# A change to a kernel

A Trainium2 kernel in raw Bass for eight cores. Each change is traced through the code before it is run; then its result is given, and at the end why.

## The inputs

From the reference program:

~~~python
D_MODEL = 1024
BATCH = 8
SEQ = 2048
DEPTH = 1
DEC_BATCH = 128
DEC_SEQ = 4
HG_HEADS = 4
HG_DK = 128
HG_DV = 128
HG_WIDTH = HG_HEADS * HG_DK
GDN_HEADS = 4
GDN_DK = 128
GDN_DV = 128
GDN_QK = GDN_HEADS * GDN_DK
GDN_V = GDN_HEADS * GDN_DV
CONV_W = 4
CONV_CH = 2 * GDN_QK + GDN_V
MEM_LEN = 256
MEM_HEADS = 4
MEM_HD = 128
MEM_WIDTH = MEM_HEADS * MEM_HD
N_BRANCH = 3
FF_RAW = -(-8 * D_MODEL // 3)
FFN_HIDDEN = -(-FF_RAW // 256) * 256
IN_WIDTH = 4 * HG_WIDTH + CONV_CH + GDN_V + 2 * GDN_HEADS + MEM_WIDTH + N_BRANCH * D_MODEL
CHUNK = 64
EPS = 1e-6
F32 = jnp.float32
def setup_inputs(seed: int = 0) -> dict:
    key = jax.random.key(seed)
    ks = iter(jax.random.split(key, 32))
    def nrm(shape, scale):
        return jax.random.normal(next(ks), shape, F32) * scale
    def gain(shape):
        return 1.0 + nrm(shape, 0.05)
    a_log = jnp.log(jax.random.uniform(next(ks), (DEPTH, GDN_HEADS), F32, 1.0, 16.0))
    dtv = jnp.exp(jax.random.uniform(next(ks), (DEPTH, GDN_HEADS), F32,
                                     math.log(1e-3), math.log(1e-1)))
    dt_bias = dtv + jnp.log(-jnp.expm1(-dtv))
    return {
        "x_prompt": nrm((BATCH, SEQ, D_MODEL), 1.0),
        "x_sample": nrm((DEC_BATCH, DEC_SEQ, D_MODEL), 1.0),
        "mem_prompt": nrm((BATCH, MEM_LEN, D_MODEL), 1.0),
        "cache_mem_k": nrm((DEPTH, DEC_BATCH, MEM_LEN, MEM_HEADS, MEM_HD), 1.0),
        "cache_mem_v": nrm((DEPTH, DEC_BATCH, MEM_LEN, MEM_HEADS, MEM_HD), 1.0),
        "state_hgrn": nrm((DEPTH, DEC_BATCH, HG_HEADS, HG_DK, HG_DV), 0.5),
        "state_gdn": nrm((DEPTH, DEC_BATCH, GDN_HEADS, GDN_DK, GDN_DV), 0.1),
        "state_gdn_conv": nrm((DEPTH, DEC_BATCH, CONV_W - 1, CONV_CH), 1.0),
        "hg_lb_logits": nrm((DEPTH + 1, HG_WIDTH), 0.5),
        "g_pre_mix": gain((DEPTH, D_MODEL)),
        "w_in": nrm((DEPTH, D_MODEL, IN_WIDTH), D_MODEL ** -0.5),
        "w_conv": nrm((DEPTH, CONV_W, CONV_CH), 0.5),
        "a_log": a_log,
        "dt_bias": dt_bias,
        "g_hg_out": gain((DEPTH, HG_WIDTH)),
        "g_gdn_out": gain((DEPTH, GDN_DV)),
        "g_mem": gain((DEPTH, D_MODEL)),
        "w_mem_kv": nrm((DEPTH, D_MODEL, 2 * MEM_WIDTH), D_MODEL ** -0.5),
        "w_br_hg": nrm((DEPTH, HG_WIDTH, D_MODEL), HG_WIDTH ** -0.5),
        "w_br_gdn": nrm((DEPTH, GDN_V, D_MODEL), GDN_V ** -0.5),
        "w_br_mem": nrm((DEPTH, MEM_WIDTH, D_MODEL), MEM_WIDTH ** -0.5),
        "w_out": nrm((DEPTH, D_MODEL, D_MODEL), D_MODEL ** -0.5),
        "g_post_mix": gain((DEPTH, D_MODEL)),
        "g_pre_ffn": gain((DEPTH, D_MODEL)),
        "w_ffn_in": nrm((DEPTH, D_MODEL, 2 * FFN_HIDDEN), D_MODEL ** -0.5),
        "w_ffn_out": nrm((DEPTH, FFN_HIDDEN, D_MODEL), FFN_HIDDEN ** -0.5),
        "g_post_ffn": gain((DEPTH, D_MODEL)),
    }
~~~

## The kernel

This version passes the check below. Parts that the changes do not touch are left out, as marked.

~~~python
import numpy as np
import ml_dtypes
import concourse.bass as bass
import concourse.mybir as mybir
from concourse.ap import AP
from concourse.bass_utils import run_bass_kernel_spmd
F32 = mybir.dt.float32
BF16 = mybir.dt.bfloat16
AF = mybir.ActivationFunctionType
ALU = mybir.AluOpType
NCORES = 8
D = 1024
# ... lines 13 to 15 left out
NTOK = SEQ + NS * TS
MEM = 256
# ... lines 18 to 21 left out
SB_TOP = 229344
class Sig:
# ... lines 24 to 29 left out
    def up(self, *key):
        self.n += self.step
        if self.filled:
            assert self.count[key] == self.n, (self.sem, key)
        else:
            assert key not in self.count, (self.sem, key)
            self.count[key] = self.n
        return self.sem, self.step
    def at(self, key):
        return self.count[key] if self.filled else 0
# ... lines 40 to 42 left out
    def then_inc(self, sem, step):
        return self
COUNTING = Counting()
class Eng:
# ... lines 47 to 52 left out
    def wait_ge(self, sig, *key):
        if sig is None:
            return
        value = sig.at(key)
        if self.h is None or value <= self.seen.get(id(sig), 0):
            return
        self.flush()
        self.last = (sig.sem, value)
        self.seen[id(sig)] = value
# ... lines 62 to 70 left out
    def dma(self, out, in_):
        if self.h is None:
            return COUNTING
        self.flush()
        return self.h.dma_start(out=out, in_=in_)
# ... lines 76 to 79 left out
    def tr(self, out, in_, ident):
# ... lines 81 to 83 left out
    def act(self, out, in_, func, **kw):
        if self.h is None:
            return COUNTING
        return self.go(self.h.activation(out=out, in_=in_, func=func, **kw))
# ... lines 88 to 91 left out
    def ts(self, out, in0, s1, s2, op0, op1=None):
        if self.h is None:
            return COUNTING
        if op1 is None:
            return self.go(self.h.tensor_scalar(out=out, in0=in0, scalar1=s1, scalar2=None, op0=op0))
        return self.go(self.h.tensor_scalar(out=out, in0=in0, scalar1=s1, scalar2=s2, op0=op0, op1=op1))
# ... lines 98 to 105 left out
    def memset(self, out, val):
        if self.h is None:
            return COUNTING
        return self.go(self.h.memset(out, val))
# ... lines 110 to 118 left out
    before = e.turn.get(bank, (None,))
    e.turn[bank] = (sig,) + key
    return before
class Place:
    def __init__(self, nc):
        self.nc = nc
        self.off = SB_BASE
        self.n = 0
    def at(self, name, shape, dtype, off):
        per = 2 if dtype == BF16 else 4
        for x in shape[1:]:
            per *= x
        assert off % 32 == 0 and off >= SB_BASE and off + per <= SB_TOP, (name, off, per)
        self.n += 1
        self.off = (off + per + 31) // 32 * 32
        return self.nc.alloc_sbuf_tensor_at("%s_%d" % (name, self.n), list(shape), dtype, offset=off)
    def new(self, name, shape, dtype):
        return self.at(name, shape, dtype, self.off)
# ... lines 137 to 203 left out
def build_program():
    nc = bass.Bass("TRN2", target_bir_lowering=False)
    A = Place(nc)
# ... lines 207 to 212 left out
    mem_prompt = din("mem_prompt", [MEM, D])
# ... lines 214 to 219 left out
    g_pre_mix = din("g_pre_mix", [D])
    w_hg = din("w_in_hgrn", [128, 8, 2048])
    w_gd = din("w_in_gdn", [128, 8, 2056])
    w_mq = din("w_in_mem", [128, 8, 512])
    w_gate = din("w_in_gates", [8, 128, 8, 3, 128])
# ... lines 225 to 229 left out
    g_mem = din("g_mem", [D])
    w_mem_kv = din("w_mem_kv", [128, 8, 1024])
    w_br_hg = din("w_br_hg", [128, 4, D])
    w_br_gdn = din("w_br_gdn", [128, 4, D])
    w_br_mem = din("w_br_mem", [128, 4, D])
# ... lines 235 to 242 left out
    lmask_d = din("lmasks", [128, 1024], BF16)
# ... lines 244 to 263 left out
    lmk = A.new("lmk", [128, 8, 128], BF16)
# ... lines 265 to 268 left out
    def C(name, rows=128):
        o, w = CONST_OFFS[name]
        return cst[0:rows, o:o + w]
    VROWS = [
        ("g_pre_mix", g_pre_mix.rearrange("(k p) -> k p", p=128), 8),
        ("g_mem", g_mem.rearrange("(k p) -> k p", p=128), 8),
# ... lines 275 to 290 left out
    assert col <= 128
    for i, name in enumerate(("lb", "oml", "tmp4", "halfoml", "fbias", "noml")):
        VC[name] = 128 + 4 * i
    def vc(name, k=0, n=1):
        c0 = VC[name] + k
        return vec[:, c0:c0 + n]
    k_cst = sig("consts_loaded", 16)
    k_lmk = sig("level_masks_loaded", 16)
    k_vrow = sig("vector_rows_loaded", 16)
# ... lines 300 to 312 stand in the diff
        e.wait_ge(*turn(e, 7, k_dve, "vec"))
        e.tr(PS[7][:, 0:128], vrow[:, :], C("ident")).then_inc(*k_pe.up("vec"))
    def act_consts(e):
        e.wait_ge(k_dve, "t4")
        e.act(vc("tmp4", 0, 4), vc("tmp4", 0, 4), AF.Exp).then_inc(*k_act.up("t4"))
    def dve_consts(e):
        e.memset(vrow[:, :], 0.0).then_inc(*k_dve.up("vrow0"))
        e.wait_ge(k_cst, "cst")
        e.copy(ident_bf[:, :], C("ident")).then_inc(*k_dve.up("ident"))
# ... lines 322 to 327 stand in the diff
        e.ts(vc("tmp4", 0, 4), vc("tmp4", 0, 4), 1.0, None, ALU.add).then_inc(*k_dve.up("t4p"))
        e.wait_ge(k_dve, "t4p")
        e.recip(vc("lb", 0, 4), vc("tmp4", 0, 4)).then_inc(*k_dve.up("lb"))
        e.wait_ge(k_dve, "lb")
        e.ts(vc("oml", 0, 4), vc("lb", 0, 4), -1.0, 1.0, ALU.mult, ALU.add).then_inc(*k_dve.up("oml"))
        e.wait_ge(k_dve, "oml")
        e.ts(vc("halfoml", 0, 4), vc("oml", 0, 4), 0.5, None, ALU.mult).then_inc(*k_dve.up("halfoml"))
        e.wait_ge(k_dve, "halfoml")
        e.tt(vc("fbias", 0, 4), vc("lb", 0, 4), vc("halfoml", 0, 4), ALU.add).then_inc(*k_dve.up("fbias"))
        e.ts(vc("noml", 0, 4), vc("halfoml", 0, 4), -1.0, None, ALU.mult).then_inc(*k_dve.up("vecs"))
    OFF_XNT = A.off
    OFF_OHG = OFF_XNT + 33792
    OFF_OGDN = OFF_OHG + 16896
    OFF_OMEM = OFF_OGDN + 16896
    OFF_MRG = OFF_OMEM + 16896
    OFF_MRG_END = OFF_MRG + 33792
    xnT = A.at("xnT", [128, 8, NTOK], BF16, OFF_XNT)
    ogdnT = A.at("ogdnT", [128, 4, NTOK], BF16, OFF_OHG)
    ohgT = A.at("ohgT", [128, 4, NTOK], BF16, OFF_OGDN)
    omemT = A.at("omemT", [128, 4, NTOK], BF16, OFF_OMEM)
    mrgT = A.at("mrgT", [128, 8, NTOK], BF16, OFF_MRG)
    def x_rows(ti):
# ... lines 350 to 352 left out
    def rows_of(ti):
        return 128 if ti < 16 else 64
    wa_ld = [sig("weights_a_k%d" % k, 16) for k in range(8)]
    wb_ld = [sig("weights_b_k%d" % k, 16) for k in range(8)]
    n_ld = [sig("norm_rows%d" % i, 16) for i in range(3)]
    n_pe = sig("norm_pe")
    n_act = sig("norm_act")
    n_dve = sig("norm_dve")
    class Norm:
        def __init__(self, tag, rows, ntiles, gname, dst, off):
            A.off = off
            self.tag, self.rows, self.ntiles, self.gname, self.dst = tag, rows, ntiles, gname, dst
            self.xb = [A.new("xt%d" % i, [128, D], F32) for i in range(3)]
            self.xs = [A.new("xs%d" % i, [128, D], BF16) for i in range(3)]
            self.junk = [A.new("junk%d" % i, [128, D], BF16) for i in range(3)]
            self.stat = A.new("stat", [128, 96], F32)
    def sp_norm(e, N):
# ... lines 370 to 376 stand in the diff
            rows = rows_of(ti)
            st = lambda c: N.stat[0:rows, c + ti:c + ti + 1]
            xt = N.xb[ti % 3]
            e.wait_ge(n_dve, N.tag, "stat0")
            e.wait_ge(n_ld[ti % 3], N.tag, ti)
            if ti >= 3:
                e.wait_ge(n_act, N.tag, "sq", ti - 3)
            e.act(N.junk[ti % 3][0:rows, :], xt[0:rows, :], AF.Square, accum_out=st(0)).then_inc(*n_act.up(N.tag, "sq", ti))
            yield
            e.wait_ge(n_act, N.tag, "sq", ti)
# ... lines 387 to 397 stand in the diff
        for ti in range(N.ntiles):
# ... lines 399 to 417 stand in the diff
    wqkv = A.new("wqkv", [128, 8, 1536], BF16)
    off_wz = A.off
    wz = A.new("wz", [128, 8, 520], BF16)
    OFF_WHG = A.off
    dgw = A.new("gdgw", [128, 48, 128], BF16)
    cext = A.new("gcext", [128, 12, 3 + WG], BF16)
    cact = A.new("gcact", [128, 8, WG], F32)
    gth = [A.new("gth%d" % i, [128, 2, WG], BF16) for i in range(2)]
    gsqb = A.new("gsq", [128, 8, WG], BF16)
# ... lines 427 to 432 stand in the diff
    PTb = [[A.new("gPT%d_%d" % (i, c), [128, 4, 128], BF16) for c in range(2)] for i in range(2)]
    Vb = [A.new("gVb%d" % c, [128, 4, 128], BF16) for c in range(2)]
    assert A.off - off_lev >= 16384
    off_lnv = A.off
    glnv = A.new("glnv", [128, 4, WG], F32)
    off_qn = A.off
# ... lines 439 to 453 left out
    off_NT = A.off
    NT = [[A.new("gNT%d_%d" % (i, c), [128, 4, 128], BF16) for c in range(2)] for i in range(2)]
    off_kbg = A.off
# ... lines 457 to 460 left out
    PTF = [A.new("gPTF%d" % c, [128, 4, 128], BF16) for c in range(2)]
# ... lines 462 to 473 left out
    whg = A.at("whg", [128, 8, 2048], BF16, OFF_WHG)
    cvs = A.at("gcvs", [128, 12, 64], F32, off_lnv)
    gS0q = [A.at("gS0_%d" % q, [128, 4, 4, 128], F32, off_wqkv + 8192 * q if q < 3 else off_wz) for q in range(4)]
    gS0bf = [A.at("gS0bf%d" % q, [128, 4, 4, 128], BF16, off_lev + 4096 * q) for q in range(4)]
    cmask = A.at("gcmask", [128, 16, 64], F32, off_qn)
    nwm = [A.at("gnwm%d" % i, [128, 4, 4, 64], BF16, off_NT + 2048 * i) for i in range(2)]
    vnm = [A.at("gvnm%d" % i, [64, 4, 4, 128], BF16, (off_lnv, off_kbg)[i]) for i in range(2)]
# ... lines 481 to 521 left out
    def pe_gdn(e):
# ... lines 523 to 529 left out
        def st_b(j):
            (tok0, W, TT, cs, is_s) = GW[j]
            e.wait_ge(n_dve, "x", "dst", 16)
# ... lines 533 to 541 left out
        def st_g(j):
# ... lines 543 to 546 left out
            for c in cs:
                ts = slice(c * TT, (c + 1) * TT)
# ... lines 549 to 565 left out
        def st_a(j):
            (tok0, W, TT, cs, is_s) = GW[j]
            def pair(p):
                ps = bank(g_act, "cx", j, p)
                for cc in range(2):
                    for k in range(8):
                        e.wait_ge(wa_ld[k], "gdn")
# ... lines 573 to 591 left out
            e.wait_ge(n_dve, "x", "dst", 16)
# ... lines 593 to 647 left out
        def st_l(j):
# ... lines 649 to 651 left out
            N = NT[j % 2]
# ... lines 653 to 776 left out
    def act_gdn(e):
# ... lines 778 to 882 left out
        def st_l(j):
# ... lines 884 to 886 left out
            for k in range(1, K):
                nxt = k % 2
                yield
                for c in cs:
# ... lines 891 to 894 left out
                    if k < K - 1:
                        dst = PTb[nxt][c]
                    else:
                        dst = PTF[c]
# ... lines 899 to 952 left out
    def dve_gdn(e):
# ... lines 954 to 1002 left out
        def st_a(j):
            (tok0, W, TT, cs, is_s) = GW[j]
            def act_in(p):
                dst = cact[:, 2 * p:2 * p + 2, 0:W] if p < 4 else vTb[:, 2 * p - 8:2 * p - 6, 0:W]
# ... lines 1007 to 1013 left out
                e.stt(dst, gth[p % 2][:, :, 0:W], 1.0, two(PS[gbk["cact", j, p]], W), ALU.add, ALU.mult).then_inc(*g_dve.up("cact", j, p))
# ... lines 1015 to 1092 left out
        def st_l(j):
# ... lines 1094 to 1096 left out
            e.wait_ge(k_lmk, "lmk")
# ... lines 1098 to 1113 left out
        def st_r(j):
# ... lines 1115 to 1120 left out
            if not is_s:
                for c in cs:
# ... lines 1123 to 1129 left out
                    else:
                        e.wait_ge(g_dve, "zs", j, 1)
                        e.ts(zsg[:, :, 0:W], zsg[:, :, 0:W], gghalf[:, 0:1], None, ALU.mult).then_inc(*g_dve.up("zsg", j))
# ... lines 1133 to 1141 left out
            else:
# ... lines 1143 to 1145 left out
                e.ts(zsg[:, :, 0:W], zsg[:, :, 0:W], gghalf[:, 0:1], None, ALU.mult).then_inc(*g_dve.up("zsg", j))
# ... lines 1147 to 1185 left out
        e.wait_ge(n_dve, "x", "dst", 16)
# ... lines 1187 to 1189 left out
        e.ts(gghalf[:, :], vc("g_gdn", 0, 1), 0.5, None, ALU.mult)
        e.memset(gS32[:, :, :], 0.0)
        e.memset(gSbf[:, :, :], 0.0).then_inc(*g_dve.up("S00"))
        e.wait_ge(g_act, "nA")
        e.ts(gnA[:, :], gnA[:, :], -1.0, None, ALU.mult).then_inc(*g_dve.up("nA"))
# ... lines 1195 to 1205 stand in the diff
            negm = C("negB_s", 64) if is_s else C("negG_p")
            nsm = C("nmaskBs_s", 64) if is_s else C("nmaskGs_p")
            negb = AP(negm.tensor, negm.offset, [list(negm.ap[0]), [0, 4], list(negm.ap[1])])
            nsb = AP(nsm.tensor, nsm.offset, [list(nsm.ap[0]), [0, 4], list(nsm.ap[1])])
            for c in cs:
                e.wait_ge(g_dve, "D1a", j, c)
                e.tt(D1[c][0:TT, :, 0:TT], D1[c][0:TT, :, 0:TT], negb, ALU.add).then_inc(*g_pool.up("D1", j, c))
            for k in range(3 * j, min(3 * j + 3, 22)):
                e.dma(w_ffn_in_h[k], w_ffn_in[k]).then_inc(*c_in.up(k))
                e.dma(w_ffn_out_h[k], w_ffn_out[128 * k:128 * k + 128, :]).then_inc(*c_out.up(k))
# ... lines 1216 to 1221 left out
        def st_p(j):
            (tok0, W, TT, cs, is_s) = GW[j]
            N = NT[j % 2]
            for c in cs:
                idb = AP(ident_bf, 0, [[128, TT], [0, 4], [1, TT]])
                e.wait_ge(g_dve, "NT", j, c)
                e.tt(N[c][0:TT, :, 0:TT], N[c][0:TT, :, 0:TT], idb, ALU.add).then_inc(*g_pool.up("NTI", j, c))
# ... lines 1229 to 1239 left out
        def st_l(j):
            if GW[j][4]:
                e.wait_ge(g_pe, "qs", 8, 1, 1)
                e.wait_ge(g_dve, "kn", 8)
                for k in range(8):
                    e.dma(whg[:, k, :], w_hg[:, k, :]).then_inc(*wb_ld[k].up("hgrn"))
# ... lines 1246 to 1249 left out
    def sp_gdn(e):
        e.wait_ge(g_act, "cvo", 7, 5)
        e.dma(o_conv_p, cvp[:, :, :]).then_inc(*g_cvo[0].up(7))
        e.wait_ge(g_act, "cvo", 8, 5)
        e.dma(o_conv_s, cvs[:, :, :]).then_inc(*g_cvo[1].up(8))
        e.wait_ge(g_pe, "ktr", 8)
        e.wait_ge(g_pe, "qk", 8, 0)
        e.dma(cmask[:, :, :], cmask_d).then_inc(*g_cm.up("cm"))
        for q in range(4):
            e.wait_ge(g_pe, "z", 8 if q == 3 else 7, 1)
            e.wait_ge(g_pe, "c", 8, 5)
            e.dma(gS0q[q][:, :, :, :], st_gdn_in[q]).then_inc(*g_s0[q].up(q))
        for q in range(4):
            e.wait_ge(g_dve, "S0u", 4 * q + 3)
            e.dma(o_gdn_s[q], gS0q[q][:, :, :, :]).then_inc(*g_s0o.up(q))
        e.wait_ge(g_dve, "S", 7, 1)
        e.dma(o_gdn_p, gS32[:, :, :]).then_inc(*g_so.up("S"))
    WH = 256
    A.off = OFF_OMEM
# ... lines 1269 to 1274 left out
    A.off = OFF_WHG_END
# ... lines 1276 to 1305 left out
        for n, (sti, ti) in enumerate(HTL):
# ... lines 1307 to 1426 left out
    def act_hgrn(e):
# ... lines 1428 to 1431 left out
        def stage_a(sti):
# ... lines 1433 to 1436 left out
            for ti in range(ntile):
                e.wait_ge(h_pe, "v", sti, ti)
                e.act(v_sb[0:TT, ti, :], bank()[0:TT, :], AF.Copy).then_inc(*h_act.up("v", sti, ti))
# ... lines 1440 to 1442 left out
            for h in range(4):
                e.wait_ge(h_pe, "f", sti, h)
                e.act(thf[:, h, 0:W], bank()[:, 0:W], AF.Tanh, scale=0.5).then_inc(*h_act.up("thf", sti, h))
            for h in range(4):
                e.wait_ge(h_pe, "g", sti, h)
                e.act(thg[:, h, 0:W], bank()[:, 0:W], AF.Tanh, scale=0.5).then_inc(*h_act.up("thg", sti, h))
            yield
            yield
            for h in range(4):
                e.wait_ge(h_dve, "kk", sti, h)
                e.act(thf[:, h, 0:W], thf[:, h, 0:W], AF.Ln, scale=vc("halfoml", h), bias=vc("fbias", h)).then_inc(*h_act.up("logf", sti, h))
            yield
            yield
            for h in range(4):
                e.wait_ge(h_dve, "G", sti, h)
                e.act(eG[:, h, 0:W], hG[:, h, 0:W], AF.Exp).then_inc(*h_act.up("eG", sti, h))
                e.act(thf[:, h, 0:W], hG[:, h, 0:W], AF.Exp, scale=-1.0).then_inc(*h_act.up("eNG", sti, h))
# ... lines 1460 to 1463 left out
        def stage_b1(n):
# ... lines 1465 to 1468 left out
            e.act(hktok_2[n % 2][0:TT, :, :], PSB[4][0:TT, 0:512].rearrange("p (h d) -> p h d", h=4), AF.Copy).then_inc(*h_act.up("ktok", n))
            yield
            yield
        def stage_b2(n):
            sti, ti = HTL[n]
            (tok0, W, ntile, TT, is_s) = HSTS[sti]
            if not is_s:
                for b in range(2):
                    e.wait_ge(h_dve, "Sm", n, b)
                    e.act(hSbf[:, :, :], hS32[:, :, :], AF.Copy).then_inc(*h_act.up("Sbf", n, b))
                    yield
                e.wait_ge(h_pe, "o", n)
            else:
                for grp in range(4):
# ... lines 1483 to 1485 left out
                    e.act(hS0bf[:, :, :, :], hS0[:, :, :, :], AF.Copy).then_inc(*h_act.up("S0bf", grp))
# ... lines 1487 to 1491 left out
            if n > 0:
                e.wait_ge(h_act, "rstd", n - 1)
            e.act(hlnv[:, 0:nn], PS[2][:, 0:nn], AF.Ln, scale=1.0 / 128, bias=EPS).then_inc(*h_act.up("ln", n))
# ... lines 1495 to 1497 left out
            e.act(hrstd[:, 0:nn], hlnv[:, 0:nn], AF.Exp, scale=-0.5).then_inc(*h_act.up("rstd", n))
# ... lines 1499 to 1501 left out
    def dve_hgrn(e):
# ... lines 1503 to 1506 left out
        def stage_a(sti):
# ... lines 1508 to 1515 left out
            for h in range(4):
# ... lines 1517 to 1519 left out
                e.ts(thg[:, h, 0:W], thg[:, h, 0:W], hghalf[:, h:h + 1], None, ALU.mult).then_inc(*h_dve.up("sg", sti, h))
            yield
            for h in range(4):
                e.wait_ge(h_act, "thf", sti, h)
                e.ts(hkk[:, h, 0:W], thf[:, h, 0:W], vc("noml", h), vc("halfoml", h), ALU.mult, ALU.add).then_inc(*h_dve.up("kk", sti, h))
# ... lines 1525 to 1546 left out
        def stage_b2(n):
# ... lines 1548 to 1584 left out
            e.wait_ge(h_act, "rstd", n)
# ... lines 1586 to 1592 left out
        e.ts(hghalf[:, :], vc("g_hg", 0, 4), 0.5, None, ALU.mult).then_inc(*h_dve.up("ghalf"))
# ... lines 1594 to 1608 left out
    def sp_hgrn(e):
        gdn_done(e)
        for grp in range(4):
            i0 = 4 * grp
            if grp > 0:
                e.wait_ge(h_s0o, grp - 1)
            e.dma(hS0[:, :, :, :], st_hg_in[grp]).then_inc(*h_s0.up(grp))
            e.wait_ge(h_dve, "S0u", grp, 3)
            e.dma(o_hg_s[grp], hS0[:, :, :, :]).then_inc(*h_s0o.up(grp))
# ... lines 1618 to 1632 stand in the diff
    qTs = A.new("mqTs", [128, 4, 64], BF16)
    ETs = A.new("mETs", [128, 2, 4, 64], BF16)
    off_kc = A.off
# ... lines 1636 to 1641 stand in the diff
    m_kc = sig("mem_cache_loaded", 16)
    m_kvo = [sig("mem_%s_stored" % s, 16) for s in "kv"]
    MSTS = [(512 * i, h) for i in range(4) for h in range(4)]
    def hgrn_done(e):
        e.wait_ge(h_dve, "o", 16)
        e.wait_ge(h_act, "rstd", 16)
# ... lines 1648 to 1651 left out
    def pe_mem(e):
        pe_norm(e, NM)
        for h in range(4):
            e.wait_ge(*turn(e, h % 2, m_act, "KT", h))
            e.wait_ge(n_dve, "m", "dst", 1)
            for k in range(8):
                e.wait_ge(wa_ld[k], "kv")
                m = e.mm(PS[h % 2][:, 0:MEM], wkv[:, k, h * 128:(h + 1) * 128], memnT[:, k, :], start=(k == 0), stop=(k == 7))
            m.then_inc(*m_pe.up("KT", h))
        for mt in range(2):
            for kv in range(2):
                e.wait_ge(*turn(e, 2 + kv, m_act, "kvo", mt, kv))
                for k in range(8):
                    m = e.mm(PS[2 + kv][:, :], memnT[:, k, mt * 128:(mt + 1) * 128], wkv[:, k, kv * 512:(kv + 1) * 512], start=(k == 0), stop=(k == 7))
                m.then_inc(*m_pe.up("kvo", mt, kv))
        for n, (tok0, h) in enumerate(MSTS):
            par = n % 2
            e.wait_ge(*turn(e, par, m_act, "q", n))
            for k in range(8):
                e.wait_ge(wb_ld[k], "mq")
                m = e.mm(PS[par][:, :], wq[:, k, h * 128:(h + 1) * 128], xnT[:, k, tok0:tok0 + 512], start=(k == 0), stop=(k == 7))
            m.then_inc(*m_pe.up("q", n))
            for c in range(2):
                e.wait_ge(*turn(e, 2 + c, m_act, "E", n, c))
                e.wait_ge(m_act, "q", n)
                e.mm(PS[2 + c][:, :], KT[:, h, c * 128:(c + 1) * 128], mqT[:, par, :]).then_inc(*m_pe.up("s", n, c))
# ... lines 1678 to 1685 left out
            m.then_inc(*m_pe.up("den", n))
        for h in range(4):
# ... lines 1688 to 1690 left out
            m.then_inc(*m_pe.up("qs", h))
        e.wait_ge(*turn(e, 2, m_act, "ETs"))
        for q in range(4):
            i0 = 4 * q
            for ii in range(4):
# ... lines 1696 to 1700 left out
                m.then_inc(*m_pe.up("kt", q, ii))
# ... lines 1702 to 1710 left out
            m.then_inc(*m_pe.up("ks", q))
        e.wait_ge(*turn(e, 3, m_dve, "oms"))
        e.wait_ge(m_act, "ETs")
        for q in range(4):
            i0 = 4 * q
            e.wait_ge(m_kc, "v", q)
            for ii in range(4):
                i = i0 + ii
                for h in range(4):
                    for c in range(2):
                        m = e.mm(PS[3][:, h * 64 + 4 * i:h * 64 + 4 * i + 4], Vc[:, ii, c, h * 128:(h + 1) * 128], ETs[:, c, h, 4 * i:4 * i + 4],
                                 start=(i == 0 and h == 0 and c == 0), stop=(i == 15 and c == 1 and h == 3))
            m.then_inc(*m_pe.up("pv", q))
# ... lines 1724 to 1726 left out
        m.then_inc(*m_pe.up("dens"))
    def act_mem(e):
        hgrn_done(e)
        act_norm(e, NM)
        e.wait_ge(n_dve, "m", "dst", 1)
        for h in range(4):
            e.wait_ge(m_pe, "KT", h)
            e.act(KT[:, h, :], PS[h % 2][:, 0:MEM], AF.Copy).then_inc(*m_act.up("KT", h))
        for mt in range(2):
            for kv in range(2):
                e.wait_ge(m_pe, "kvo", mt, kv)
                e.act(kvo[:, kv, mt, :], PS[2 + kv][:, :], AF.Copy).then_inc(*m_act.up("kvo", mt, kv))
        for n, (tok0, h) in enumerate(MSTS):
            par = n % 2
            e.wait_ge(m_pe, "q", n)
            e.act(mqT[:, par, :], PS[par][:, :], AF.Copy, scale=128.0 ** -0.5).then_inc(*m_act.up("q", n))
            for c in range(2):
                e.wait_ge(m_pe, "s", n, c)
                e.act(mET[:, c, :], PS[2 + c][:, :], AF.Exp).then_inc(*m_act.up("E", n, c))
        for h in range(4):
            e.wait_ge(m_pe, "qs", h)
            e.act(qTs[:, h, :], PS[h % 2][:, 0:64], AF.Copy, scale=128.0 ** -0.5).then_inc(*m_act.up("qs", h))
        for q in range(4):
            for ii in (0, 2):
                e.wait_ge(m_pe, "kt", q, ii)
                e.act(KcT[:, ii, :, :], PSB[0][:, 0:1024].rearrange("p (a m) -> p a m", a=8), AF.Copy).then_inc(*m_act.up("Kt", q, ii))
        e.wait_ge(m_pe, "ks", 3)
# ... lines 1754 to 1759 stand in the diff
            e.copy(Vsb[:, mt, :], kvo[:, 1, mt, :]).then_inc(*m_dve.up("Vsb", mt))
        for n, (tok0, h) in enumerate(MSTS):
            par = n % 2
            e.wait_ge(m_pe, "den", n)
            if n > 0:
# ... lines 1765 to 1768 left out
        for q in range(4):
            for ii in (1, 3):
                e.wait_ge(m_pe, "kt", q, ii)
                e.copy(KcT[:, ii, :, :], PSB[1][:, 0:1024].rearrange("p (a m) -> p a m", a=8)).then_inc(*m_dve.up("Kt", q, ii))
        e.wait_ge(m_pe, "dens")
# ... lines 1774 to 1777 left out
    def pool_mem(e):
        hgrn_done(e)
        e.wait_ge(n_pe, "m", "tr", 1)
        for k in range(8):
            e.dma(wkv[:, k, :], w_mem_kv[:, k, :]).then_inc(*wa_ld[k].up("kv"))
# ... lines 1783 to 1788 stand in the diff
        e.wait_ge(m_pe, "kt", 3, 3)
        for q in range(4):
            if q > 0:
                e.wait_ge(m_pe, "pv", q - 1)
            e.dma(Vc[:, :, :, :], cache_v[q]).then_inc(*m_kc.up("v", q))
    def sp_mem(e):
        hgrn_done(e)
        sp_norm(e, NM)
        e.wait_ge(m_act, "kvo", 1, 1)
# ... lines 1798 to 1809 stand in the diff
    MG = [(fc, t0, W) for fc in range(8) for (t0, W) in TGS]
    r_pe = sig("merge_pe")
    r_act = sig("merge_act")
    r_dve = sig("merge_dve")
    r_pool = sig("merge_pool")
    r_br = [sig("branch_weights_loaded%d" % b, 16) for b in range(3)]
    r_wg = [sig("gate_weights_loaded%d" % i, 16) for i in range(3)]
    def mem_done(e):
        e.wait_ge(m_dve, "oms")
        e.wait_ge(m_act, "ETs")
        e.wait_ge(m_pe, "dens")
        e.wait_ge(m_kvo[0], "k")
        e.wait_ge(m_kvo[1], "v")
    def pe_merge(e):
        for j, (fc, t0, W) in enumerate(MG):
            for b in range(3):
# ... lines 1826 to 1828 left out
                e.wait_ge(r_wg[fc % 3], fc)
                e.wait_ge(m_dve, "oms")
                for k in range(8):
                    m = e.mm(PS[par][:, 0:W], wg[fc % 3][:, k, b, :], xnT[:, k, t0:t0 + W], start=(k == 0), stop=(k == 7))
                m.then_inc(*r_pe.up("g", n))
                e.wait_ge(*turn(e, 2 + par, r_dve, "st", n))
                e.wait_ge(r_br[b], "br")
                for kc in range(4):
                    m = e.mm(PS[2 + par][:, 0:W], wbr[:, b, kc, fc * 128:(fc + 1) * 128], obs[b][:, kc, t0:t0 + W], start=(kc == 0), stop=(kc == 3))
                m.then_inc(*r_pe.up("b", n))
    def act_merge(e):
        mem_done(e)
        for j, (fc, t0, W) in enumerate(MG):
            for b in range(3):
                n = 3 * j + b
                e.wait_ge(r_pe, "g", n)
                if n > 1:
                    e.wait_ge(r_dve, "st", n - 2)
                e.act(mgth[n % 2][:, 0:W], PS[n % 2][:, 0:W], AF.Tanh, scale=0.5).then_inc(*r_act.up("th", n))
            e.wait_ge(r_pool, "ad", n)
            e.act(mrgT[:, fc, t0:t0 + W], mgacc[:, 0:W], AF.Copy, scale=0.5).then_inc(*r_act.up("mr", j))
    def dve_merge(e):
        mem_done(e)
        for j, (fc, t0, W) in enumerate(MG):
            for b in range(3):
                n = 3 * j + b
                e.wait_ge(r_act, "th", n)
                e.wait_ge(r_pe, "b", n)
                if b == 0:
                    if j > 0:
                        e.wait_ge(r_act, "mr", j - 1)
                    dst = mgacc
                else:
                    if n > 1:
# ... lines 1863 to 1881 stand in the diff
                n = 3 * j + b
                e.wait_ge(r_dve, "st", n)
                if b == 2:
                    e.wait_ge(r_pool, "ad", n - 1)
# ... lines 1886 to 1888 left out
    assert OFF_H_END <= OFF_MRG
    OFF_HNT = OFF_MRG_END
    OFF_HNT_END = OFF_HNT + 33792
    hall = A.at("hall", [128, 17, D], F32, OFF_H)
    hnT = A.at("hnT", [128, 8, NTOK], BF16, OFF_HNT)
    A.off = OFF_HNT_END
    gpm = A.new("gpm", [128, D], F32)
    oxt = [A.new("oxt%d" % i, [128, D], F32) for i in range(2)]
    ojk = A.new("ojk", [128, D], BF16)
    ojunk = A.new("ojunk", [128, 512], BF16)
    A.off = OFF_WO + 16384
    ohs = [A.new("ohs%d" % i, [128, D], BF16) for i in range(2)]
# ... lines 1901 to 1906 left out
    def merge_done(e):
        e.wait_ge(r_act, "mr", 39)
        e.wait_ge(r_dve, "st", 119)
        e.wait_ge(r_pool, "ad", 119)
        e.wait_ge(r_pe, "b", 119)
    def ost(ti, c):
        return ostat[0:rows_of(ti), ti, c:c + 1]
    def pe_out(e):
        for ti in range(17 + 2):
            if ti < 17:
                rows = rows_of(ti)
# ... lines 1918 to 1925 left out
            if ti >= 2:
                tj = ti - 2
                rows = rows_of(tj)
# ... lines 1929 to 1933 left out
                m.then_inc(*o_pe.up("tr", tj))
    def act_out(e):
        merge_done(e)
        e.wait_ge(o_dve, "stat0")
        for ti in range(17 + 1):
            if ti < 17:
# ... lines 1940 to 1946 left out
                e.act(ost(ti, 3), ost(ti, 2), AF.Ln, scale=1.0 / D, bias=EPS).then_inc(*o_act.up("ln", ti))
                e.wait_ge(o_act, "ln", ti)
                e.act(ost(ti, 4), ost(ti, 3), AF.Exp, scale=-0.5).then_inc(*o_act.up("rs", ti))
            if ti >= 1:
# ... lines 1951 to 1957 left out
                e.act(ost(tj, 6), ost(tj, 5), AF.Ln, scale=1.0 / D, bias=EPS).then_inc(*o_act.up("ln2", tj))
                e.wait_ge(o_act, "ln2", tj)
                e.act(ost(tj, 7), ost(tj, 6), AF.Exp, scale=-0.5).then_inc(*o_act.up("rs2", tj))
    def dve_out(e):
        merge_done(e)
        e.memset(ostat[:, :, :], 0.0).then_inc(*o_dve.up("stat0"))
        e.wait_ge(o_gpm, "gpm")
        for ti in range(17 + 3):
# ... lines 1966 to 1969 left out
            if 2 <= ti < 19:
# ... lines 1971 to 1973 left out
                if tj > 1:
                    e.wait_ge(o_pe, "tr", tj - 2)
                e.ts(ohs[tj % 2][0:rows, :], hall[0:rows, tj, :], ost(tj, 7), None, ALU.mult).then_inc(*o_dve.up("hs", tj))
# ... lines 1977 to 1982 left out
            if ti >= 3:
# ... lines 1984 to 1986 left out
                e.wait_ge(o_pe, "tr", tj)
                e.tt(hnT[:, :, 128 * tj:128 * tj + rows], src, bc_free(vc("g_pre_ffn", 0, 8), rows), ALU.mult).then_inc(*o_dve.up("hn", tj))
    def pool_out(e):
# ... lines 1990 to 1992 left out
        for j in range(3):
            e.dma(wfi[j][:, :, :, :], w_ffn_in_h[j]).then_inc(*f_wfi[j].up(j))
        for ti in range(17):
# ... lines 1996 to 1999 left out
    def sp_out(e):
        merge_done(e)
        e.dma(gpm[:, :], g_post_mix.partition_broadcast(128)).then_inc(*o_gpm.up("gpm"))
        for ti in range(17):
# ... lines 2004 to 2006 left out
            e.dma(oxt[ti % 2][0:rows, :], x_rows(ti)).then_inc(*n_ld[ti % 2].up("o", ti))
    A.off = OFF_H_END
# ... lines 2009 to 2011 left out
    A.off = OFF_HNT_END
# ... lines 2013 to 2018 left out
    A.off = SB_BASE
# ... lines 2020 to 2042 left out
    def out_done(e):
        e.wait_ge(o_dve, "hn", 16)
        e.wait_ge(o_act, "rs2", 16)
        e.wait_ge(o_pe, "tr", 16)
        e.wait_ge(o_pool, "h", 16)
    def pe_ffn(e):
        e.wait_ge(o_dve, "hn", 16)
        yc = 0
        for p, (p0, PW) in enumerate(PASSES):
            for m in FM[p]:
# ... lines 2053 to 2055 left out
                for u in range(2):
                    e.wait_ge(*turn(e, par + u, f_dve, "s2" if u == 0 else "at", m))
# ... lines 2058 to 2061 left out
            for tl in range(4 + (PW > 512)):
                rows = rows_of(4 * p + tl)
                for half in range(2):
                    b = 4 + 2 * (tl % 2) + half
                    e.wait_ge(*turn(e, b, f_dve, "y", yc, half))
                    e.wait_ge(f_dve, "at", FM[p][-1])
# ... lines 2068 to 2072 left out
    def act_ffn(e):
        out_done(e)
        yc = 0
        for p, (p0, PW) in enumerate(PASSES):
            for m in FM[p]:
# ... lines 2078 to 2081 left out
                e.act(fth[:, 0:SW], PS[2 * (m % 2)][:, 0:SW], AF.Tanh, scale=0.5).then_inc(*f_act.up("th", m))
            for tl in range(4 + (PW > 512)):
                rows = rows_of(4 * p + tl)
                for half in range(2):
                    e.wait_ge(f_pe, "y", yc, half)
                    e.wait_ge(f_dve, "stat0", yc)
# ... lines 2088 to 2091 left out
                e.act(fstat[0:rows, 3:4], fstat[0:rows, 2:3], AF.Ln, scale=1.0 / D, bias=EPS).then_inc(*f_act.up("ln", yc))
                e.wait_ge(f_act, "ln", yc)
                e.act(fstat[0:rows, 3:4], fstat[0:rows, 3:4], AF.Exp, scale=-0.5).then_inc(*f_act.up("rs", yc))
                yc += 1
    def dve_ffn(e):
        out_done(e)
        yc = 0
        for p, (p0, PW) in enumerate(PASSES):
            for m in FM[p]:
                (_, nb, j, _, s0, SW) = FB[m]
                e.wait_ge(f_act, "th", m)
                if m > 0:
                    e.wait_ge(f_dve, "at", m - 1)
# ... lines 2105 to 2107 left out
                e.stt(actT[:, j, s0:s0 + SW], fs2[:, 0:SW], 0.5, PS[2 * (m % 2) + 1][:, 0:SW], ALU.mult, ALU.mult).then_inc(*f_dve.up("at", m))
            for tl in range(4 + (PW > 512)):
# ... lines 2110 to 2113 left out
                e.memset(fstat[:, :], 0.0).then_inc(*f_dve.up("stat0", yc))
# ... lines 2115 to 2124 left out
    def pool_ffn(e):
        out_done(e)
        yc = 0
        for p, (p0, PW) in enumerate(PASSES):
            for j in range(22):
# ... lines 2130 to 2132 left out
                if nb > 2:
                    e.dma(wfi[nb % 3][:, :, :, :], w_ffn_in_h[j]).then_inc(*f_wfi[nb % 3].up(nb))
                if p == 0:
                    e.dma(wfo(j), w_ffn_out_h[j]).then_inc(*f_wfo.up(j))
            for tl in range(4 + (PW > 512)):
                ti = 4 * p + tl
                rows = rows_of(ti)
# ... lines 2140 to 2143 left out
    def sp_ffn(e):
        out_done(e)
        e.dma(gpf[:, :], g_post_ffn.partition_broadcast(128)).then_inc(*f_gpf.up("gpf"))
        for yc, (p, tl) in enumerate(YT):
            ti = 4 * p + tl
            e.wait_ge(f_pool, "y", yc)
            if ti < 16:
                e.dma(y_prompt[128 * ti:128 * ti + 128, :], fyt[yc % 2][:, :]).then_inc(*f_y[yc % 2].up(yc))
            else:
                e.dma(y_sample[:, :], fyt[yc % 2][0:64, :]).then_inc(*f_y[yc % 2].up(yc))
# ... lines 2154 to 2163 left out
    def pe_program(e):
        pe_consts(e)
        pe_norm(e, NX)
        pe_gdn(e)
        pe_hgrn(e)
        pe_mem(e)
        pe_merge(e)
# ... lines 2171 to 2178 stand in the diff
        act_merge(e)
# ... lines 2180 to 2187 stand in the diff
        dve_merge(e)
# ... lines 2189 to 2194 stand in the diff
        pool_merge(e)
# ... lines 2196 to 2202 stand in the diff
        sp_mem(e)
        sp_out(e)
        sp_ffn(e)
        e.flush()
    for program in (pe_program, act_program, dve_program, pool_program, sp_program):
# ... lines 2208 to 2233 left out
def kernel(**inputs):
# ... lines 2235 to 2239 left out
    weights = {
# ... lines 2241 to 2245 left out
        "w_br_hg": pk(inputs["w_br_hg"][0]),
        "w_br_gdn": pk(inputs["w_br_gdn"][0]),
        "w_br_mem": pk(inputs["w_br_mem"][0]),
# ... lines 2249 to 2297 left out
~~~

## The check

Each version is built for the chip and then run in the instruction-level simulator with its race detector on. The run must end, and the outputs must be finite and agree with the reference within bounds. A version can fail by a data race, a semaphore race, a deadlock, NaN or inf, wrong values, a read of memory that it has not written, or a refusal by the build. The simulator fills memory that was never written with NaN and refuses most reads of bytes that still belong to an earlier tile. The race detector takes semaphore waits and drains, with what follows from them, as order. Queue order serves between TensorE's matmuls and transposes, except in the row-tile case below; on another engine it does not order a compute instruction's write after an earlier compute instruction's read, whatever the distance. It also counts as data races, when nothing orders them, two engines on one PSUM bank and 32-partition quadrant, reads included; two matmuls from different row tiles of one tiling mode into one bank and quadrant; and two Pool instructions in which different Q7 cores both read or both write the same 16 partitions, the cores being counted from each operand's start partition. A wait on an engine's compute instruction covers its earlier compute instructions. Most reads of SBUF or PSUM bytes last written under another tensor's name are refused, padding included.

## Change 1, to the kernel above

~~~diff
--- before.py
+++ after.py
@@ -300,13 +300,14 @@
     k_pe = sig("consts_pe")
     k_act = sig("consts_act")
     k_dve = sig("consts_dve")
-    def sp_consts(e):
+    def pool_consts(e):
         e.dma(cst[:, :], consts_d).then_inc(*k_cst.up("cst"))
-        e.dma(lmk[:, :, :].rearrange("p k t -> p (k t)"), lmask_d).then_inc(*k_lmk.up("lmk"))
         e.wait_ge(k_dve, "vrow0")
         for name, src, n in VROWS:
             c0 = VC[name]
             e.dma(vrow[c0:c0 + n, 0:src.shape[-1]], src).then_inc(*k_vrow.up(name))
+    def pool_masks(e):
+        e.dma(lmk[:, :, :].rearrange("p k t -> p (k t)"), lmask_d).then_inc(*k_lmk.up("lmk"))
     def pe_consts(e):
         e.wait_ge(k_cst, "cst")
         e.wait_ge(k_vrow, "dt_bias")
@@ -322,6 +323,7 @@
         e.memset(ones_bf[:, :], 1.0).then_inc(*k_dve.up("ones"))
         e.wait_ge(k_pe, "vec")
         e.copy(vec[:, 0:128], PS[7][:, 0:128]).then_inc(*k_dve.up("vec"))
+    def dve_bounds(e):
         e.wait_ge(k_dve, "vec")
         e.tt(vc("tmp4", 0, 4), vc("l1", 0, 4), vc("l0", 0, 4), ALU.subtract).then_inc(*k_dve.up("t4"))
         e.wait_ge(k_act, "t4")
@@ -370,7 +372,7 @@
         for ti in range(N.ntiles):
             rows = rows_of(ti)
             if ti >= 3:
-                e.wait_ge(n_act, N.tag, "xs", ti - 3)
+                e.wait_ge(n_dve, N.tag, "xs", ti - 3)
             e.dma(N.xb[ti % 3][0:rows, :], N.rows(ti)).then_inc(*n_ld[ti % 3].up(N.tag, ti))
     def act_norm(e, N):
         def chain(ti):
@@ -387,11 +389,6 @@
             e.act(st(32), st(0), AF.Ln, scale=1.0 / D, bias=EPS).then_inc(*n_act.up(N.tag, "ln", ti))
             e.wait_ge(n_act, N.tag, "ln", ti)
             e.act(st(64), st(32), AF.Exp, scale=-0.5).then_inc(*n_act.up(N.tag, "rstd", ti))
-            e.wait_ge(n_act, N.tag, "rstd", ti)
-            if ti >= 3:
-                e.wait_ge(n_pe, N.tag, "tr", ti - 3)
-            e.act(N.xs[ti % 3][0:rows, :], xt[0:rows, :], AF.Copy, scale=st(64)).then_inc(*n_act.up(N.tag, "xs", ti))
-            yield
             yield
         staggered([chain(ti) for ti in range(N.ntiles)], 3)
     def pe_norm(e, N):
@@ -399,19 +396,28 @@
             rows = rows_of(ti)
             e.wait_ge(k_dve, "ones")
             e.wait_ge(*turn(e, ti % 3, n_dve, N.tag, "dst", ti))
-            e.wait_ge(n_act, N.tag, "xs", ti)
+            e.wait_ge(n_dve, N.tag, "xs", ti)
             for k in range(8):
                 t = e.tr(PSB[ti % 3][:, k * 128:k * 128 + rows], N.xs[ti % 3][0:rows, k * 128:(k + 1) * 128], ident_bf[0:rows, 0:rows])
             t.then_inc(*n_pe.up(N.tag, "tr", ti))
+    def dve_stat(e, N):
+        e.memset(N.stat[:, :], 0.0).then_inc(*n_dve.up(N.tag, "stat0"))
     def dve_norm(e, N):
-        e.memset(N.stat[:, :], 0.0).then_inc(*n_dve.up(N.tag, "stat0"))
+        def scale(ti):
+            rows = rows_of(ti)
+            e.wait_ge(n_act, N.tag, "rstd", ti)
+            if ti >= 3:
+                e.wait_ge(n_pe, N.tag, "tr", ti - 3)
+            e.ts(N.xs[ti % 3][0:rows, :], N.xb[ti % 3][0:rows, :], N.stat[0:rows, 64 + ti:65 + ti], None, ALU.mult).then_inc(*n_dve.up(N.tag, "xs", ti))
+        scale(0)
         for ti in range(N.ntiles):
             rows = rows_of(ti)
+            if ti + 1 < N.ntiles:
+                scale(ti + 1)
             src = PSB[ti % 3][:, 0:1024].rearrange("p (k t) -> p k t", k=8)[:, :, 0:rows]
             e.wait_ge(k_dve, "vec")
             e.wait_ge(n_pe, N.tag, "tr", ti)
             e.tt(N.dst[:, :, 128 * ti:128 * ti + rows], src, bc_free(vc(N.gname, 0, 8), rows), ALU.mult).then_inc(*n_dve.up(N.tag, "dst", ti))
-    NX = Norm("x", x_rows, 17, "g_pre_mix", xnT, OFF_OHG)
     WG = 256
     A.off = OFF_OGDN
     off_wqkv = A.off
@@ -427,6 +433,8 @@
     OFF_WHG_END = OFF_WHG + 32768
     assert A.off >= OFF_WHG_END
     off_lev = A.off
+    NX = Norm("x", x_rows, 17, "g_pre_mix", xnT, off_lev)
+    A.off = off_lev
     D1 = [A.new("gD1_%d" % c, [128, 4, 128], F32) for c in range(2)]
     T1 = [A.new("gT1_%d" % c, [128, 4, 128], BF16) for c in range(2)]
     Tn = [[A.new("gTn%d_%d" % (i, c), [128, 4, 128], BF16) for c in range(2)] for i in range(2)]
@@ -1195,11 +1203,9 @@
         gdn_all(st_l, st_r, st_g, st_a, st_p, st_b)
     def pool_gdn(e):
         for k in range(8):
-            e.wait_ge(n_pe, "x", "tr", 16)
-            e.wait_ge(n_dve, "x", "dst", 16)
+            e.dma(wqkv[:, k, :], w_gd[:, k, 0:1536]).then_inc(*wa_ld[k].up("gdn"))
             e.dma(wz[:, k, :], w_gd[:, k, 1536:2056]).then_inc(*g_wz.up(k))
-        for k in range(8):
-            e.dma(wqkv[:, k, :], w_gd[:, k, 0:1536]).then_inc(*wa_ld[k].up("gdn"))
+        pool_masks(e)
         e.dma(crow[:, :, :, :], st_conv_in).then_inc(*g_crow.up("crow"))
         def st_g(j):
             (tok0, W, TT, cs, is_s) = GW[j]
@@ -1618,15 +1624,9 @@
         e.wait_ge(h_dve, "Sm", 15, 1)
         e.dma(o_hg_p, hS32[:, :, :]).then_inc(*h_so.up("S"))
     A.off = OFF_MRG
-    memnT = A.new("memnT", [128, 8, MEM], BF16)
-    off_m = A.off
-    NM = Norm("m", lambda ti: mem_prompt[128 * ti:128 * ti + 128, :], 2, "g_mem", memnT, off_m)
-    A.off = off_m
-    wkv = A.new("wkv", [128, 8, 1024], BF16)
     wq = A.new("wmq", [128, 8, 512], BF16)
     KT = A.new("mKT", [128, 4, MEM], BF16)
     Vsb = A.new("mVsb", [128, 2, 512], BF16)
-    kvo = A.new("mkvo", [128, 2, 2, 512], F32)
     mqT = A.new("mqT", [128, 2, 512], BF16)
     mET = A.new("mET", [128, 2, 512], BF16)
     mrden = A.new("mrden", [128, 512], F32)
@@ -1636,6 +1636,12 @@
     Kc = A.at("mKc", [128, 4, 2, 512], BF16, off_kc)
     KcT = A.new("mKcT", [128, 4, 8, 128], BF16)
     Vc = A.at("mVc", [128, 4, 2, 512], BF16, off_kc)
+    off_mk = A.off
+    kvo = A.new("mkvo", [128, 2, 2, 512], F32)
+    memnT = A.new("memnT", [128, 8, MEM], BF16)
+    off_m = A.off
+    wkv = A.new("wkv", [128, 8, 1024], BF16)
+    NM = Norm("m", lambda ti: mem_prompt[128 * ti:128 * ti + 128, :], 2, "g_mem", memnT, off_m)
     m_pe = sig("mem_pe")
     m_act = sig("mem_act")
     m_dve = sig("mem_dve")
@@ -1754,6 +1760,7 @@
         e.act(ETs[:, :, :, :].rearrange("p c h t -> p (c h t)"), PS[2][:, :], AF.Exp).then_inc(*m_act.up("ETs"))
     def dve_mem(e):
         hgrn_done(e)
+        dve_stat(e, NM)
         dve_norm(e, NM)
         for mt in range(2):
             e.wait_ge(m_act, "kvo", mt, 1)
@@ -1783,6 +1790,9 @@
         for k in range(8):
             e.dma(wq[:, k, :], w_mq[:, k, :]).then_inc(*wb_ld[k].up("mq"))
         for q in range(4):
+            if q == 1:
+                e.wait_ge(m_pe, "kvo", 1, 1)
+                pool_merge_weights(e)
             if q > 0:
                 e.wait_ge(m_pe, "kt", q - 1, 3)
             e.dma(Kc[:, :, :, :], cache_k[q]).then_inc(*m_kc.up("k", q))
@@ -1798,12 +1808,14 @@
         e.dma(o_mk.rearrange("(mt p) c -> p mt c", p=128), kvo[:, 0, :, :]).then_inc(*m_kvo[0].up("k"))
         e.dma(o_mv.rearrange("(mt p) c -> p mt c", p=128), kvo[:, 1, :, :]).then_inc(*m_kvo[1].up("v"))
     TGS = [(0, 512), (512, 512), (1024, 512), (1536, 512), (2048, 64)]
-    A.off = OFF_MRG_END
-    wbr = A.new("wbr", [128, 3, 4, D], BF16)
-    wg = [A.new("wgate%d" % i, [128, 8, 3, 128], BF16) for i in range(3)]
+    assert off_mk <= OFF_MRG_END + 4096
+    A.off = OFF_MRG_END + 4096
     mgth = [A.new("mgth%d" % i, [128, 512], F32) for i in range(2)]
     mgacc = A.new("mgacc", [128, 512], F32)
     mgterm = A.new("mgterm", [128, 512], F32)
+    wg = [A.new("wgate%d" % i, [128, 8, 3, 128], BF16) for i in range(3)]
+    wbr = A.new("wbr", [128, 3, 4, D], BF16)
+    assert A.off <= SB_TOP - 20480
     OFF_WO = A.off
     wo = A.new("wo", [128, 8, D], BF16)
     obs = (ohgT, ogdnT, omemT)
@@ -1863,19 +1875,20 @@
                         e.wait_ge(r_pool, "ad", n - 1 if b == 2 else n - 2)
                     dst = mgterm
                 e.stt(dst[:, 0:W], mgth[n % 2][:, 0:W], 1.0, PS[2 + n % 2][:, 0:W], ALU.add, ALU.mult).then_inc(*r_dve.up("st", n))
+    def load_gates(e, fc):
+        if fc > 2:
+            e.wait_ge(r_pe, "g", 3 * (5 * (fc - 3) + 4) + 2)
+        e.dma(wg[fc % 3][:, :, :, :], w_gate[fc]).then_inc(*r_wg[fc % 3].up(fc))
+    def pool_merge_weights(e):
+        load_gates(e, 0)
+        for b, wsrc in enumerate((w_br_hg, w_br_gdn, w_br_mem)):
+            e.dma(wbr[:, b, :, :], wsrc).then_inc(*r_br[b].up("br"))
+        load_gates(e, 1)
     def pool_merge(e):
         mem_done(e)
-        def load(fc):
-            if fc > 2:
-                e.wait_ge(r_pe, "g", 3 * (5 * (fc - 3) + 4) + 2)
-            e.dma(wg[fc % 3][:, :, :, :], w_gate[fc]).then_inc(*r_wg[fc % 3].up(fc))
-        for b, wsrc in enumerate((w_br_hg, w_br_gdn, w_br_mem)):
-            e.dma(wbr[:, b, :, :], wsrc).then_inc(*r_br[b].up("br"))
-        load(0)
-        load(1)
         for j, (fc, t0, W) in enumerate(MG):
             if j % 5 == 0 and fc + 2 < 8:
-                load(fc + 2)
+                load_gates(e, fc + 2)
             if j % 5 == 1:
                 e.dma(wo[:, fc, :], w_out[:, fc, :]).then_inc(*wb_ld[fc].up("wo"))
             for b in (1, 2):
@@ -2171,8 +2184,8 @@
         pe_out(e)
         pe_ffn(e)
     def act_program(e):
+        act_norm(e, NX)
         act_consts(e)
-        act_norm(e, NX)
         act_gdn(e)
         act_hgrn(e)
         act_mem(e)
@@ -2180,8 +2193,10 @@
         act_out(e)
         act_ffn(e)
     def dve_program(e):
+        dve_stat(e, NX)
         dve_consts(e)
         dve_norm(e, NX)
+        dve_bounds(e)
         dve_gdn(e)
         dve_hgrn(e)
         dve_mem(e)
@@ -2189,6 +2204,7 @@
         dve_out(e)
         dve_ffn(e)
     def pool_program(e):
+        pool_consts(e)
         pool_gdn(e)
         pool_hgrn(e)
         pool_mem(e)
@@ -2196,7 +2212,6 @@
         pool_out(e)
         pool_ffn(e)
     def sp_program(e):
-        sp_consts(e)
         sp_norm(e, NX)
         sp_gdn(e)
         sp_hgrn(e)
~~~

### Trace

1. The hunks, in order.
 - `sp_consts` becomes `pool_consts` plus `pool_masks`: cst, vrow, lmk; `k_cst`, `k_vrow`, `k_lmk`.
 - `dve_bounds` is split off `dve_consts`.
 - `sp_norm` waits `n_dve xs` instead of `n_act xs`.
 - `act_norm` loses the Copy into `N.xs`.
 - `pe_norm` waits `n_dve xs`. `dve_stat` is new, and `dve_norm` gains `scale`.
 - `NX` moves from OFF_OHG to `off_lev`.
 - `pool_gdn` drops its waits on x `tr` 16 and `dst` 16, and interleaves the wqkv and wz loads.
 - Mem layout: wq, KT, Vsb, mqT, mET, mrden come first; kvo, memnT, wkv and NM move behind `Vc`.
 - `dve_mem` calls `dve_stat`; `pool_mem` calls `pool_merge_weights` at q == 1.
 - Merge layout: mgth, mgacc, mgterm, wg, wbr start at OFF_MRG_END + 4096. The gate and branch loaders are split.
 - The program lists are reordered.

2. Constants: can the new order deadlock? Pool loads cst, then waits `k_dve vrow0`, whose memset waits on nothing. `dve_consts` waits cst, and later `k_pe vec`. `pe_consts` waits cst and vrow. ACT now runs `act_norm` before `act_consts`, and `act_consts` waits `k_dve t4`, which is raised in `dve_bounds` after `dve_norm`. `dve_norm` needs ACT's `rstd`, which comes before `act_consts`. `dve_bounds` then waits `k_act t4`, which ACT reaches after its norm. The chain runs one way; no cycle.

3. Norm pipeline, NX, 17 tiles, three slots.
 - DVE: `scale(0)` waits rstd 0; the ti = 0 trip runs `scale(1)`, then waits tr 0 and writes dst 0. At ti = 2, `scale(3)` waits rstd 3 and tr 0; PE has tr 0 without anything later.
 - SP's load 3 waits `n_dve xs 0`, which follows rstd 0, which follows sq 0. So ACT's read of `xb[0]` and DVE's read of it both precede the reload.
 - Last trip: ti = 16 has no next scale.
 - A middle trip, ti = 7: `scale(8)` writes `xs[2]` after tr 5, the last reader of that slot.
 - PE's bank turn for tile 3 waits dst 0, which DVE writes in trip 0. Nothing circular.
 - `scale` is a `tensor_scalar` with a [rows, 1] fp32 scalar, fp32 input in SBUF and bf16 output; the Trainium skill's VectorE page allows a [P, 1] operand read per partition. The same-engine hazard warned of there does not arise, because stat is written by ACT and waited for through rstd. Closed.

4. Does NX at `off_lev` collide with the early weight loads? Relative to OFF_OGDN: wqkv 24576, wz 8320 (OFF_WHG at 32896), dgw 12288, cext 6216 padded to 6240, cact 8192, gth 2048, gsq 4096, so `off_lev` is 65760. Pool's wqkv and wz loads end at 32896, clear of NX. `Norm` takes 12288 + 6144 + 6144 + 384 = 24960 bytes.
 The printed GDN prologue on DVE waits `n_dve x dst 16` first, and PE's `st_a` and `st_b` do the same. The `crow` load has lost its wait by this change, and where crow lies is in the left-out lines; that cannot be settled from the printed code.

5. Mem layout, relative to OFF_MRG. wq 8192, KT 2048, Vsb 2048, mqT 2048, mET 2048, mrden 2048 reach 18432. qTs 512 and ETs 1024 give `off_kc` = 19968.
 `Kc` is at 19968 to 28160. `KcT = A.new(...)` is 4*8*128*2 = 8192 bytes, at 28160 to 36352.
 Then `Vc = A.at("mVc", ..., off_kc)`. `Place.at` ends with `self.off = (off + per + 31) // 32 * 32`, so `A.off` goes back to 19968 + 8192 = 28160. Next, `off_mk = A.off` is 28160, and `kvo = A.new(...)`, 2*2*512*4 = 8192 bytes, lies at 28160 to 36352. That is exactly `KcT`. The new assert, `off_mk <= OFF_MRG_END + 4096`, compares 28160 with 37888 and passes, so it does not notice.

6. Is the sharing of `kvo` and `KcT` ordered?
 - Writer of kvo: ACT, `kvo[:, kv, mt, :]`, four blocks of 2048 bytes.
 - Readers: DVE's `e.copy(Vsb[:, mt, :], kvo[:, 1, mt, :])`, and two SP DMAs after `e.wait_ge(m_act, "kvo", 1, 1)`, which raise `m_kvo[0]` and `m_kvo[1]`.
 - Later writers: ACT into `KcT[:, ii]` for ii 0 and 2; DVE into ii 1 and 3. Each ii is 2048 bytes: ii 0 is kvo[0, 0], ii 1 is kvo[0, 1], ii 2 is kvo[1, 0], ii 3 is kvo[1, 1].

 ACT's first KcT write waits only `e.wait_ge(m_pe, "kt", q, ii)`. PE reaches kt 0 after the n loop, the query loop and the K cache load. The cache load is on Pool, which at q = 0 waits on nothing from SP. DVE's write likewise waits `m_pe kt`.

7. Might some other wait carry the store's completion? `m_kvo` is waited in the printed text only in `mem_done`, at merge, after all KcT writes. In `sp_mem`, SP's increments before that are its norm loads, which complete before kvo is made. Issuing on SP orders nothing for ACT, and the DMA page of the Trainium skill makes the full completion count the point at which a DMA is known to be done. Some lines around kt are left out, but they are unchanged from a version where kvo had its own bytes and needed no such wait. So the store's reads of kvo and the ACT and DVE writes of KcT stand unordered. In time the store probably ends well before kt 0, with 16 query steps between, so values may come out right; the detector counts order, not timing.
 DVE's own Vsb reads are ordered: Vsb feeds PE's work before kt, and ACT and DVE wait on kt.

8. The remaining mem pieces. memnT at 36352 to 40448; wkv at 40448 to 56832; NM at 40448 to 65408. wkv waits `n_pe m tr 1`, which follows both tiles' sq, rstd and xs, so the overlaid xb and xs have been read.

9. Merge loads: mgth from 37888, mgacc from 41984, mgterm from 44032, wg from 46080, wbr 64512 to 89088. wg[0] and wg[1] (46080 to 58368) cover wkv and NM's xs; Pool waits `m_pe kvo 1 1`, after PE's last wkv read. wbr touches NM's stat at 65024, whose last reader is `scale`, before tr 1. mgth over memnT is written after `mem_done`. None reaches KcT or kvo. `A.off <= SB_TOP - 20480` leaves 16384 for wo and 4096 for ohs; SB_BASE is not printed, so the absolute total cannot be formed.

10. Weighing. The certain fault is the placement of kvo on KcT through the rewound `A.off`: the DMA stores of K and V race with the KcT evacuations on every schedule. The crow load is only a possible fault of the same kind. No deadlock or illegal operand was found. The forecast is a data race.

Verdict before the run: it fails with a data race (chance of passing: 5 in 100).

### Result

The version failed with a data race.

~~~text
RaceCondition: Single-core race (core 0)
WRITE(mKcT_150_192) without proper synchronization with prior op READ(mkvo_152_194) that updates mem_k_stored to 16, but this WRITE only waited on mem_k_stored >= 0. The prior op is SDMA packets on HWDGE queue of SP (qSPDynamicHW) engines 0,1,2,3,4,5,6,7,8,9,10,11,12,13,14,15 (#40 on engine 0).
Prior Instruction I-15986 :  SP DMACopy out=[dt.float32@new_mem_k_set:[[512, 128], [65536, 2], [1, 512]]] in=[dt.float32@mkvo_152_194_set:[[2048, 128], [512, 2], [1, 512]]] queue=qSPDynamicHW mode=Copy oob_is_err=True cce_op=AluOpType.bypass single_packet=False ant_dge_precooked=True  update:S[mem_k_stored]+=16
Current Instruction I-12364 : ACT Activation wait:S[mem_pe]>=77 out=[dt.bfloat16@mKcT_150_192_set:[[4096, 128], [1, 1024]]] in=[dt.bfloat16@psb0_set:[[1024, 128], [1, 1024]], 0, 1, 0] func=ActivationFunctionType.Copy  update:S[mem_act]++1
~~~

## Trying a fix

Steps 5 to 7 found this fault: the message's READ of `mkvo_152_194` by the SP store behind `mem_k_stored` and ACT's WRITE of `mKcT_150_192`, which waits only `mem_pe` >= 77, share bytes. Placing `Vc` before `KcT` keeps the rewound `A.off` from reaching `kvo`.

~~~diff
--- before.py
+++ after.py
@@ -1635,6 +1635,6 @@
     off_kc = A.off
     Kc = A.at("mKc", [128, 4, 2, 512], BF16, off_kc)
+    Vc = A.at("mVc", [128, 4, 2, 512], BF16, off_kc)
     KcT = A.new("mKcT", [128, 4, 8, 128], BF16)
-    Vc = A.at("mVc", [128, 4, 2, 512], BF16, off_kc)
     off_mk = A.off
     kvo = A.new("mkvo", [128, 2, 2, 512], F32)
~~~

Relative to OFF_MRG, `KcT` stays at 28160 to 36352 and `kvo` takes 36352 to 44544. The early `wg[0]` load begins at 46080, clear of `kvo`; `mgth`, `mgacc` and `mgterm` overwrite it after `mem_done`. `NM` now ends at 73600, and its bytes under `wbr` are finished before `kvo` 1 1. The assert compares 36352 with 37888. The unprinted `crow` placement and the waits before the `wfi` loads remain risks; a pass is likelier. Chance of passing: 77 in 100.

The patched version passed the check.

The run confirms that `kvo` and `KcT` on separate bytes pass the check, which finds no fault in the `crow` load or the waits before the `wfi` loads; the patched version was not run on a chip. The patch cures the fault. It places `kvo`, `memnT`, `wkv` and `NM` 8192 bytes later, adds no wait and takes back no part of the change. Setting `A.off` past `KcT` before `off_mk` would do too.

## Why change 1 failed

The rule that decides the case: by the Trainium skill's DMA page only the full completion count shows a DMA done, and a compute engine's write to the DMA's source bytes is unordered until a wait or drain, or what follows from them, shows the DMA done. Before the change `kvo` lay on other bytes than `KcT`, and the allocations after `Vc` began from an `A.off` set anew. A chip therefore has the hazard too; the long gap probably hides it (not run).

The trace in hindsight. The forecast was right, by the right cause. Step 5 decided it, and steps 6 and 7 showed that no wait covers the store. Step 7's remark that Vsb feeds PE's work before kt rested on left-out lines. Step 4 left the `crow` load open, and step 9 the total space: the patched version keeps both the load without its wait and the layout after OFF_MRG_END, and it passes, so the check finds neither at fault. The message names one pair, the K store and ACT's copy into ii 0. By step 6's map, the K store with DVE's copy into ii 1, and the V store with the copies into ii 2 and 3, are likely further pairs; the patch removes them too.

To carry over. When a change adds sequential allocations after an allocation at a fixed offset, recompute the allocator's cursor: a placement at an earlier offset can rewind it onto a live buffer. Then check that a DMA store from the shared bytes has its completion count waited for before the next write.
